# A change to a kernel

A Trainium2 kernel in raw Bass. Each change is traced through the code before it is run; then its result is given, and at the end why.

## The inputs

From the reference program:

~~~python
D_MODEL = 1024
BATCH = 1
SEQ = 256
DEPTH = 1
CHUNK = 64
HEAD_DIM = 64
N_HEADS_SB = 4
N_HEADS_CH = 8
CONV_CH = 256
CONV_WIDTH = 3
N_PREV_CHUNKS = 8
BAND = (N_PREV_CHUNKS + 1) * CHUNK
REL_CLIP = 128
Q_BLOCK = 128
D_SB = N_HEADS_SB * HEAD_DIM
D_CH = N_HEADS_CH * HEAD_DIM
D_MIX = D_SB + D_CH + CONV_CH
D_IN = 3 * D_SB + 3 * D_CH + 3 * CONV_CH
N_OUT_GROUPS = D_MIX // HEAD_DIM
D_FF = ((8 * D_MODEL // 3 + 255) // 256) * 256
EPS = 1e-6
GMLP_WIDTH = 768
GMLP_GROUPS = 4
GMLP_GROUP_DIM = GMLP_WIDTH // GMLP_GROUPS
GMLP_CHUNK = 128
HEADS_PER_GROUP = 4
DILATED_GROUPS = ((128, 1), (512, 4), (2048, 16))
N_ATTN_GROUPS = 3
N_ATTN_HEADS = N_ATTN_GROUPS * HEADS_PER_GROUP
ATTN_WIDTH = N_ATTN_HEADS * HEAD_DIM
ATTN_OUT_WIDTH = HEADS_PER_GROUP * HEAD_DIM
ATTN_BLOCK = 128
ROPE_THETA = 500000.0
ROT_DIM = HEAD_DIM // 4
N_BRANCHES = 2
IN_WIDTH = 2 * GMLP_WIDTH + 3 * ATTN_WIDTH + N_BRANCHES * D_MODEL
D_FF_2 = 2816
_drawn_inputs = setup_inputs
def setup_inputs(seed=0):
    out = dict(first_inputs(seed))
    for name, value in second_inputs(seed + 1).items():
        if name != "x":
            out[name + "_2"] = value
    return out
def setup_inputs(seed=0):
    import zlib
    import numpy as np
    out = dict(_drawn_inputs(seed))
    spreads = {}
    factors = {'q_norm_w': 4.219,
     'k_norm_w': 5.337,
     'out_norm_w': 3.388,
     'ffn_norm_w': 4.665,
     'mix_norm_g_2': 7.198,
     'gmlp_norm_g_2': 27.676,
     'ffn_norm_g_2': 16.537,
     'conv_b_2': 47.222,
     'final_norm_g_2': 8.111,
     'b_spatial_2': 3.419}
    for name, (base, spread) in spreads.items():
        noise = np.random.default_rng([zlib.crc32(name.encode()), seed]).standard_normal(out[name].shape)
        drawn = base * np.exp(spread * noise) if base else spread * noise
        out[name] = __import__('jax').numpy.asarray(drawn.astype(out[name].dtype))
    for name, factor in factors.items():
        out[name] = (out[name] * factor).astype(out[name].dtype)
    return out
~~~

## The kernel

This version passes the check below. Parts that the changes do not touch are left out, as marked.

~~~python
from contextlib import ExitStack
import numpy as np
import concourse.bass as bass
from concourse import mybir
F32 = mybir.dt.float32
F32R = mybir.dt.float32r
I32 = mybir.dt.int32
ALU = mybir.AluOpType
ACT = mybir.ActivationFunctionType
AX = mybir.AxisListType
P = 128
T = 256
TT = T // P
D = 1024
KT = D // P
HD = 64
EPS = 1e-6
NEG = -1e30
UNIT = 16 * P
# ... lines 20 to 23 left out
RING = 3
LEAD = 160
D_SB, D_CH, D_CV = 256, 512, 256
H_SB, H_CH = D_SB // HD, D_CH // HD
# ... lines 28 to 35 left out
ATT = NG * HG * HD
ROT = 16
ROPE_THETA = 500000.0
# ... lines 39 to 45 stand in the diff
JOBS2 += [(f"gu{j}", "f", (j,)) for j in range(3)]
BANKS2 = {name: (0, 1) for name, kind, _ in JOBS2 if kind == "p"}
BANKS2.update({name: ((0, 1), (2, 3))[i % 2] for i, name in enumerate(n for n, kind, _ in JOBS2 if kind == "f")})
# ... lines 49 to 54 left out
U_OUT1 = U_IN1 + len(IN1)
U_FF1 = U_OUT1 + KT // 2
# ... lines 57 to 70 left out
for _name, _n in (("out_norm", KT), ("ffn_norm", KT), ("mix_norm", KT), ("ffn_norm2", KT),
                  ("gmlp_norm", GMLP // P), ("q_norm", 1), ("k_norm", 1), ("conv1", 6),
                  ("conv2", 8 * FF_STEPS)):
    COLS[_name] = _at
    _at += _n
# ... lines 76 to 82 stand in the diff
STATS_BANK = (2, 7, 2, 7)
PLAN = {b: [] for b in range(8)}
PLAN[0] = [("in1", "kb"), ("in1", "qa"), ("in1", "va"), ("in1", "xc"), ("out1", 0)]
PLAN[1] = [("in1", "kb"), ("in1", "ka"), ("za", 0), ("in1", "gc"), ("out1", 1)]
PLAN[2] = [("stats", 0), ("tqb", 0), ("pvb", 0), ("ty", 0), ("out1", 2)]
PLAN[3] = [("tqb", 1), ("za", 1), ("pvb", 1), ("out1", 3)]
PLAN[4] = [("tkb", 0)] + [("sb", _h) for _h in range(0, H_CH, 2)] + [("aa", 0), ("ty", 2)]
# ... lines 90 to 96 stand in the diff
    if _kind == "p":
        for _b in BANKS2[_name]:
            PLAN[_b].append(("in2", _name))
PLAN[2] += [("up1", _i) for _i in range(FF_STEPS)] + [("stats", 2)]
for _g in range(NG):
    PLAN[2].append(("tq", _g))
    PLAN[3].append(("tk", _g))
for _f in range(KT):
    PLAN[4 + _f % 4].append(("down1", _f))
# ... lines 106 to 154 left out
def two_pi_parts():
    parts, rest = [], 2 * np.pi
    for _ in range(3):
        bits = 10 - int(np.floor(np.log2(rest)))
        part = float(np.floor(rest * 2.0 ** bits) / 2.0 ** bits)
# ... lines 160 to 162 left out
def build(nc, A, out):
    with ExitStack() as ctx:
        def sb(name, shape, dt=F32, scope=ctx):
            return scope.enter_context(nc.sbuf_tensor(name, shape, dt))
        def sem(name):
            return ctx.enter_context(nc.semaphore(name))
        raw = [sb(f"raw{s}", [P, UNIT]) for s in range(RING)]
        whi = [sb(f"whi{s}", [P, UNIT], F32R) for s in range(RING)]
        wlo = [sb(f"wlo{s}", [P, UNIT], F32R) for s in range(RING)]
# ... lines 172 to 175 left out
        yx = sb("yx", [P, KT, 2, T], F32R)
        hh, hl = hx[:, :, 0, :], hx[:, :, 1, :]
        yh, yl = yx[:, :, 0, :], yx[:, :, 1, :]
# ... lines 179 to 185 left out
        after = sb("after", [P, P], F32R)
# ... lines 187 to 192 left out
        s1 = ExitStack()
        mask_sb = sb("mask_sb", [P, 3, P], scope=s1)
        v_a = sb("v_a", [P, TT, D_SB], scope=s1)
        qkv_b = sb("qkv_b", [P, TT, 3 * D_CH], scope=s1)
        qTa = sb("qTa", [P, 2, T], scope=s1)
        kTa = sb("kTa", [P, 2, T], scope=s1)
        qTb = sb("qTb", [P, 4, T], scope=s1)
        kTb = sb("kTb", [P, 4, T], scope=s1)
        relb = sb("relb", [P, H_CH, 3 * P], scope=s1)
        Z = sb("Z", [P, H_SB, 3 * P], scope=s1)
        E = sb("E", [P, H_SB, 3 * P], scope=s1)
        S1 = sb("S1", [P, 2, 3 * P], scope=s1)
        PT1 = sb("PT1", [P, 2, 3 * P], scope=s1)
        Y = sb("Y", [P, TT, D_SB + D_CH + D_CV], scope=s1)
# ... lines 207 to 212 stand in the diff
        G = sb("G", [P, FF_K, 2, T], F32R, scope=sg)
        sg.close()
        sp_ = ExitStack()
        PT2 = sb("PT2", [P, PT_BLOCKS * P], scope=sp_)
        rtmp = sb("rtmp", [P, 4, TT * 2 * HG * 8], scope=sp_)
        sp_.close()
# ... lines 219 to 224 stand in the diff
        qT2 = sb("qT2", [P, NG, 2, T], scope=s2)
        kT2 = sb("kT2", [P, NG, 2, T], scope=s2)
        ga = sb("ga", [P, 2, T], scope=s2)
# ... lines 228 to 232 left out
        sm = ExitStack()
        mi = sb("mi", [P, 3 * P], I32, scope=sm)
        mj = sb("mj", [P, 3 * P], I32, scope=sm)
        sm.close()
        sa = ExitStack()
        S2 = sb("S2", [P, HG, NG, 3 * P], scope=sa)
        mask2 = sb("mask2", [P, NG, 3 * P], scope=sa)
        sa.close()
        xt = sb("xt", [P, TT, D], scope=s2)
        final_gain = sb("final_gain", [P, D], scope=s2)
        s2.close()
        cv = sq[:, 0:2, :]
# ... lines 245 to 251 stand in the diff
        bank = [psum[:, b, :] for b in range(8)]
        piece_loaded = [sem(f"piece_loaded{q}") for q in range(len(PIECES))]
        first_hi, piece_hi, piece_lo = sem("first_hi"), sem("piece_hi"), sem("piece_lo")
        unit_loaded = [sem(f"unit_loaded{s}") for s in range(RING)]
        unit_hi, unit_lo, unit_used = sem("unit_hi"), sem("unit_lo"), sem("unit_used")
        psum_full = [sem(f"psum_full{b}") for b in range(8)]
        psum_free = [sem(f"psum_free{b}") for b in range(8)]
        x_loaded = [sem(f"x_loaded{c}") for c in range(len(X_CHUNKS))]
        cols_loaded, bias_loaded = sem("cols_loaded"), sem("bias_loaded")
        wsp_loaded, bsp_loaded, pos_loaded = sem("wsp_loaded"), sem("bsp_loaded"), sem("pos_loaded")
        wsp_masked = sem("wsp_masked")
        h_hi, h_lo = sem("h_hi"), sem("h_lo")
        squares, folded, r_ready = sem("squares"), sem("folded"), sem("r_ready")
        sq_hi, sq_lo = sem("sq_hi"), sem("sq_lo")
        consts, mask_iota, mask_mod, masks2_done = sem("consts"), sem("mask_iota"), sem("mask_mod"), sem("masks2_done")
        pool_order, act_order, dve_order = sem("pool_order"), sem("act_order"), sem("dve_order")
        side_ready, gate_side, up_side = sem("side_ready"), sem("gate_side"), sem("up_side")
        x_done, qk_sq = sem("x_done"), sem("qk_sq")
        stats_b, root_b, qk_normed = sem("stats_b"), sem("root_b"), sem("qk_normed")
        z_soft, z_sp, z_w = sem("z_soft"), sem("z_sp"), sem("z_w")
        signs, z_hi, z_lo = sem("signs"), sem("z_hi"), sem("z_lo")
# ... lines 273 to 278 stand in the diff
        rope_in, rope_ready, q2_ready = sem("rope_in"), sem("rope_ready"), sem("q2_ready")
        s2_max, s2_exp, p2_normed = sem("s2_max"), sem("s2_exp"), sem("p2_normed")
        gates_done = sem("gates_done")
        gv_sq, gv_root, gv_normed, gv_act = sem("gv_sq"), sem("gv_root"), sem("gv_normed"), sem("gv_act")
        gu_in, u_done = sem("gu_in"), sem("u_done")
        ya_ready, ya_hi, ya_lo, yb_hi = sem("ya_ready"), sem("ya_hi"), sem("ya_lo"), sem("yb_hi")
        merged, m_hi, m_lo = sem("merged"), sem("m_hi"), sem("m_lo")
        gain_loaded, final_sq, final_part = sem("gain_loaded"), sem("final_sq"), sem("final_part")
        final_root, final_r, rest_ready = sem("final_root"), sem("final_r"), sem("rest_ready")
        out_ready, stored = sem("out_ready"), sem("stored")
# ... lines 289 to 292 left out
        def col(name, j=0):
            if name == "attn_norm":
                return attn_gain[:, j:j + 1]
            return cols[:, COLS[name] + j:COLS[name] + j + 1]
        def full(eng, b, what):
            if (b, what) in END_UNIT:
                eng.wait_ge(unit_used, END_UNIT[b, what] + 1)
            else:
                eng.wait_ge(psum_full[b], full_count(b, what))
        def free(eng, b, what):
            if use(b, what):
                eng.wait_ge(psum_free[b], use(b, what))
        def freed(eng, b, what):
            eng.wait_ge(psum_free[b], use(b, what) + 1)
# ... lines 307 to 318 left out
        def y_scr(i):
            return sq[:, 4 + 2 * (i % 2):6 + 2 * (i % 2), :]
# ... lines 321 to 358 left out
        def _(pool):
            n = 0
            def done(ins):
                nonlocal n
                n += 1
                ins.then_inc(pool_order, 1)
                pool.wait_ge(pool_order, n)
            done(pool.memset(ones[:], 1.0))
            done(pool.memset(ident[:], 0.0))
            done(pool.affine_select(out=ident[:], in_=ident[:], compare_op=ALU.not_equal, fill=1.0, base=0,
                                    pattern=[[-1, P]], channel_multiplier=1))
# ... lines 370 to 375 stand in the diff
                                   base=0, pattern=[[1, P]], channel_multiplier=-1)
            done(pool.memset(hc[:, :, 0:2], 0.0))
            pool.memset(small[:, 0:1], 0.0).then_inc(consts, 1)
            pool.wait_ge(bias_loaded, 16)
            pool.memset(relb[0:HD, :, HD:P], NEG)
            pool.memset(relb[0:HD, :, 2 * P + HD:3 * P], NEG).then_inc(consts, 1)
# ... lines 382 to 395 left out
        def _(act):
            n_order = [0]
            def done(ins):
                n_order[0] += 1
                ins.then_inc(act_order, 1)
                act.wait_ge(act_order, n_order[0])
            def split(u):
# ... lines 403 to 408 left out
                act.copy(whi[s][:], raw[s][:]).then_inc(unit_hi, 1)
            def split_piece(q):
                u, a, b = PIECES[q]
                act.wait_ge(unit_loaded[u % RING] if b == UNIT else piece_loaded[q], 16)
                act.copy(whi[u % RING][:, a:b], raw[u % RING][:, a:b]).then_inc(unit_hi if b == UNIT else piece_hi, 1)
            def h_high(gain, k, h=hh):
                act.activation(h[:, k, :], x[:, k, :], ACT.Copy, scale=col(gain, k)).then_inc(h_hi, 1)
            def root_table():
                act.activation(spare[:], ident[:, 0:1], ACT.Sqrt)
            def square2(b):
                act.activation(sq[:, 2 * b:2 * b + 2, :], x[:, 2 * b:2 * b + 2, :], ACT.Square).then_inc(squares, 1)
            def root(n):
                b = STATS_BANK[n]
                full(act, b, ("stats", n))
                act.activation(rb[:], bank[b][:, 0:T], ACT.Sqrt, bias=EPS, scale=(-1.0 if n else 1.0) / D)\
                   .then_inc(psum_free[b], 1)
            def squares_high(n):
                act.wait_ge(folded, n + 1)
                act.copy(sq_parts[n][:, 0, :], sq[:, 0, :]).then_inc(sq_hi, 1)
            def evac_tokens(blk, name, t, dst):
                b = job_banks(blk, name)[t]
                full(act, b, (("in1", "in2")[blk - 1], name))
                act.activation(dst, bank[b][:], ACT.Copy, scale=rcol[:, t:t + 1]).then_inc(psum_free[b], 1)
# ... lines 432 to 445 left out
            def tiles_of(u, U, k, what, done0, gain, h):
                for f in ends_in(u, U, k):
# ... lines 448 to 450 left out
                    act.activation(sq[:, f, :], x[:, f, :], ACT.Square).then_inc(squares, 1)
# ... lines 452 to 454 left out
            def out2_square(f):
                act.activation(sq[:, f, :], x[:, f, :], ACT.Square).then_inc(squares, 1)
# ... lines 457 to 472 left out
            act.activation(qgain[:], col("q_norm"), ACT.Copy, scale=HD ** -0.5).then_inc(act_order, 1)
# ... lines 474 to 476 left out
            def b_exp(h):
                act.wait_ge(s1_max, h + 1)
                for t in range(TT):
                    c = slice(0, P) if t == 0 else slice(P, 3 * P)
                    ins = act.activation(S1[:, h % 2, c], S1[:, h % 2, c], ACT.Exp,
                                         bias=small[:, 64 + 2 * h + t:65 + 2 * h + t],
                                         accum_out=small[:, 80 + 2 * h + t:81 + 2 * h + t])
                ins.then_inc(s1_exp, 1)
            def b_evac_pt(h):
# ... lines 486 to 488 left out
                act.copy(PT1[:, h % 2, :], bank[6 + h % 2][:, 0:3 * P]).then_inc(psum_free[6 + h % 2], 1)
            def b_gains(j):
                for r in range(2):
                    b, tile = 2 + 2 * j + r, (qTb, kTb)[j]
                    full(act, b, (("tqb", r), ("tkb", r))[j])
                    act.activation(tile[:, 2 * r:2 * r + 2, :], bank[b][:], ACT.Copy,
                                   scale=(qgain[:], col("k_norm"))[j]).then_inc(psum_free[b], 1)
            def b_square(j):
                if j:
                    act.wait_ge(stats_b, 1)
                act.activation(qk_scr, qkv_b[:, :, j * D_CH:(j + 1) * D_CH], ACT.Square).then_inc(qk_sq, 1)
            def b_root(j):
                act.wait_ge(stats_b, j + 1)
                act.activation(small[:, 32 + 16 * j:48 + 16 * j], small[:, 16 * j:16 * j + 16], ACT.Sqrt, bias=EPS,
                               scale=1.0 / HD).then_inc(root_b, 1)
            def y_square(i):
                scr = y_scr(i)
                if i >= 2:
                    act.wait_ge(y_sq, i - 1)
                if i < 2:
# ... lines 509 to 517 stand in the diff
                        ins = act.activation(scr[:, t, :], bank[7][:, t * UF:(t + 1) * UF], ACT.Square,
                                             scale=rcol[:, t:t + 1])
                    ins.then_inc(y_squared, 1)
            def y_rms(i):
                act.wait_ge(y_sq, i + 1)
                act.activation(small[:, 128 + 8 * i:136 + 8 * i], small[:, 96 + 8 * i:104 + 8 * i], ACT.Sqrt, bias=EPS,
                               scale=1.0 / HD).then_inc(y_root, 1)
            def y_high(i):
                full(act, TY[i], ("ty", i))
                for j in range(2):
# ... lines 528 to 533 stand in the diff
            for n in range(1, len(IN1)):
                if n == 2:
                    root(0)
# ... lines 537 to 553 left out
                    split(6)
                    b_gains(0)
                    b_root(1)
# ... lines 557 to 562 stand in the diff
                if n == 6:
                    evac_tokens(1, "vb", 1, qkv_cols("vb", 1))
                    split(8)
# ... lines 566 to 583 left out
                if n == 9:
# ... lines 585 to 587 left out
                    ins.then_inc(psum_free[0], 1)
# ... lines 589 to 593 left out
                    act.activation(E[:], E[:], ACT.Ln, bias=1.0).then_inc(z_soft, 1)
                if n == 10:
# ... lines 596 to 599 left out
                    act.copy(Eh[:], E[:]).then_inc(z_hi, 1)
                    split(U_OUT1)
                    y_rms(0)
                if n == 11:
                    split(U_OUT1 + 1)
                    freed(act, 0, ("in1", "xc"))
                    for f in range(2):
                        act.activation(cv[:, f, :], hc[:, f, 2:T + 2], ACT.Copy, scale=col("conv1", 3 * f + 2))\
                           .then_inc(cv_tap, 1)
                    y_square(1)
                    y_rms(1)
                    y_high(0)
                    for i in range(3):
                        freed(act, AA[i], ("aa", i))
                    act.activation(E[:], Z[:], ACT.Exp).then_inc(z_w, 1)
            split(U_OUT1 + 2)
# ... lines 616 to 628 stand in the diff
                freed(act, b, ("out1", b))
                h_high("ffn_norm", 2 * b)
                h_high("ffn_norm", 2 * b + 1)
# ... lines 632 to 636 left out
            def ff_high(blk, i):
                act.wait_ge(g_prod, 1 + FF_STEPS * blk + i)
                act.copy(G[:, 2 * i:2 * i + 2, 0, :], ua[:]).then_inc(g_hi, 1)
            def ff(blk, U, n):
                up = ("up1", "up2")[blk]
                gate = ("gate1", "gate2")[blk]
                def newest_tap(i):
                    act.wait_ge(gate_scaled, i + 1)
                    for j in range(2):
                        c = 8 * i + 4 * j
                        ins = act.activation(ga[:, j, :], ac[:, j, 2:T + 2], ACT.Identity, bias=col("conv2", c + 3),
                                             scale=col("conv2", c + 2))
                    ins.then_inc(gate_tap, 1)
                for i in range(FF_STEPS):
# ... lines 651 to 656 left out
                    act.copy(side[:], psum[:, 0:2, T:2 * T]).then_inc(gate_side, 1)
# ... lines 658 to 663 left out
                    act.copy(us[:], psum[:, 2:4, T:2 * T]).then_inc(up_side, 1)
# ... lines 665 to 673 left out
                    if blk == 1 and 2 <= i < 6:
                        j = i - 2
                        full(act, 4 + j, ("xt", j))
                        act.copy(xt[:, j % 2, j // 2 * WIDE:(j // 2 + 1) * WIDE], bank[4 + j][:]).then_inc(psum_free[4 + j], 1)
# ... lines 678 to 698 left out
            def evac_pt2(r):
                if r:
                    full(act, 7, ("o2", 0))
                for i in range(PT_BANKS):
                    w = min(4 * P, (PT_BLOCKS - 4 * i) * P)
                    full(act, 2 + i, ("pt2", r, i))
                    act.copy(PT2[:, 4 * P * i:4 * P * i + w], bank[2 + i][:, 0:w]).then_inc(psum_free[2 + i], 1)
            def yb_high(r):
                full(act, 7, ("o2", r))
                act.copy(yh[:, 6 + r, :], bank[7][:, r * T:(r + 1) * T]).then_inc(yb_hi, 1)
            for n, (name, kind, part) in enumerate(IN2):
# ... lines 710 to 719 left out
                if n in (3, 5, 7):
                    g = (n - 3) // 2
                    full(act, 2, ("tq", g))
                    act.activation(qT2[:, g, :, :], bank[2][:], ACT.Copy, scale=HD ** -0.5).then_inc(psum_free[2], 1)
                    full(act, 3, ("tk", g))
                    act.copy(kT2[:, g, :, :], bank[3][:]).then_inc(psum_free[3], 1)
# ... lines 726 to 730 left out
                if n == 15:
                    act.wait_ge(gv_sq, 1)
                    act.activation(small[:, 2:4], small[:, 0:2], ACT.Sqrt, bias=EPS, scale=1.0 / GMLP).then_inc(gv_root, 1)
                if kind == "f":
                    side_half(name, 0)
                    if n in (17, 21):
                        j = 1 if n == 17 else 0
                        act.wait_ge(gu_in, 1 if n == 17 else 2)
                        act.activation(gates[:, j, :, :], gates[:, j, :, :], ACT.Sigmoid).then_inc(gates_done, 1)
# ... lines 740 to 743 left out
                if part == 1:
# ... lines 745 to 748 left out
                    elif name == "vg":
                        for t in range(TT):
                            full(act, t, ("in2", name))
                            act.activation(v2[:, t, WIDE:ATT], bank[t][:, 0:UF], ACT.Copy, scale=rcol[:, t:t + 1])
                            act.activation(vg[:, t, 0:UF], bank[t][:, UF:WIDE], ACT.Copy, scale=rcol[:, t:t + 1])\
                               .then_inc(psum_free[t], 1)
# ... lines 755 to 759 left out
            for j in range(3):
                act.wait_ge(ya_ready, j + 1)
                act.copy(yh[:, 2 * j:2 * j + 2, :], uT[:, 2 * j:2 * j + 2, :]).then_inc(ya_hi, 1)
            split(U_WA + 1)
            split(U_WA + 2)
            split(U_OUT2)
            for b in range(4):
                if b == 2:
# ... lines 768 to 774 stand in the diff
                split(u + 2)
                for g in range(max(f - 1, 0), f + 1):
                    out2_tile(g)
# ... lines 778 to 799 left out
            def final_out(t):
                act.wait_ge(final_part, t + 1)
                act.wait_ge(final_sq, 3 + 2 * t)
                act.activation(root_out[:, t:t + 1], ss[:, 2 + t:3 + t], ACT.Sqrt, bias=root_in[:, t:t + 1],
                               scale=1.0 / D).then_inc(final_root, 1)
# ... lines 805 to 811 left out
            scr = side[:].rearrange("p j t -> p (j t)")
            freed(act, 1, ("rest2", 1))
            act.activation(scr[:, 0:CUT], xt[:, 1, WIDE:WIDE + CUT], ACT.Square, accum_out=ss_part).then_inc(final_sq, 1)
            freed(act, 0, ("rest2", 0))
            act.activation(scr[:, CUT:WIDE], xt[:, 1, WIDE + CUT:D], ACT.Square, accum_out=ss[:, 3:4]).then_inc(final_sq, 1)
            final_out(1)
        @block.vector
        def _(dve):
            n_order = [0]
            def done(ins):
                n_order[0] += 1
                ins.then_inc(dve_order, 1)
                dve.wait_ge(dve_order, n_order[0])
            def split(u):
# ... lines 826 to 829 left out
                dve.tensor_tensor(wlo[s][:], raw[s][:], whi[s][:], ALU.subtract).then_inc(unit_lo, 1)
# ... lines 831 to 932 left out
            def b_norm(j):
# ... lines 934 to 937 left out
                dve.tensor_tensor(v, v, bc(r.rearrange("p (t h) -> p t h", t=TT), 3, HD), ALU.mult).then_inc(qk_normed, 1)
            def evac_one(name, dst, scale, rows):
                b = BANKS1[name][0]
                full(dve, b, ("in1", name))
                dve.scalar_tensor_tensor(dst, bank[b][:].rearrange("p (j t) -> p j t", j=2), scale, bc(rows, 1, 2),
                                         ALU.mult, ALU.mult).then_inc(psum_free[b], 1)
            def b_max(h):
# ... lines 945 to 953 left out
                ins.then_inc(psum_free[4 + h % 2], 1)
# ... lines 955 to 957 left out
            def heads_out(q):
# ... lines 959 to 963 left out
                dve.tensor_tensor(Y[:, :, c:c + 4 * HD].rearrange("p t (h d) -> p h t d", d=HD),
                                  bank[b][:].rearrange("p (h t d) -> p h t d", h=4, t=TT),
                                  bc(r.rearrange("p (h t) -> p h t", t=TT), 3, HD), ALU.mult)\
                   .then_inc(psum_free[b], 1)
# ... lines 968 to 991 left out
            def y_sums(i):
                dve.wait_ge(y_squared, i + 1)
                dve.tensor_reduce(small[:, 96 + 8 * i:104 + 8 * i], y_scr(i).rearrange("p t (h d) -> p t h d", d=HD), AX.X,
                                  ALU.add).then_inc(y_sq, 1)
            def y_norm(i):
                c = OUT1[i] * UF
                r = small[:, 128 + 8 * i:136 + 8 * i]
# ... lines 999 to 1005 stand in the diff
                rows = bc(r.rearrange("p (t h) -> p t h", t=TT), 3, HD)
# ... lines 1007 to 1015 stand in the diff
                    f = 2 * OUT1[i] + j
# ... lines 1017 to 1022 stand in the diff
                    for f in range(2):
                        ins = dve.scalar_tensor_tensor(cv[:, f, :], hc[:, f, tap:tap + T], col("conv1", 3 * f + tap),
                                                       cv[:, f, :], ALU.mult, ALU.add)
                    done(ins)
            def log_weights(i):
                full(dve, AA[i], ("aa", i))
                z = Z[:, 2 * i:2 * i + 2, 0:T] if i < 2 else Z[:, :, T:T + P]
                dve.tensor_tensor(z, z, bank[AA[i]][:].rearrange("p (h q) -> p h q", h=(2, 2, 4)[i]), ALU.add)\
                   .then_inc(psum_free[AA[i]], 1)
            split(3)
            for n in range(1, len(IN1)):
# ... lines 1034 to 1053 left out
                if n == 8:
# ... lines 1055 to 1058 left out
                    for h in range(H_SB):
                        full(dve, ZA[h], ("za", h))
                        dve.tensor_tensor(Z[:, h, :], bank[ZA[h]][:, 0:3 * P], mask_sb[:], ALU.add)\
                           .then_inc(psum_free[ZA[h]], 1)
# ... lines 1063 to 1067 left out
                if n == 10:
# ... lines 1069 to 1072 left out
                    dve.scalar_tensor_tensor(E[:], Z[:], 0.0, E[:], ALU.max, ALU.add).then_inc(z_sp, 1)
                    y_sums(0)
                    dve.wait_ge(z_hi, 1)
                    dve.tensor_tensor(El[:], E[:], Eh[:], ALU.subtract).then_inc(z_lo, 1)
# ... lines 1077 to 1079 left out
                if n == 11:
                    full(dve, 0, ("in1", "xc"))
                    freed(dve, 1, ("in1", "gc"))
                    dve.tensor_tensor(hc[:, :, 2:T + 2], g_in, bank[0][:].rearrange("p (j t) -> p j t", j=2), ALU.mult)\
                       .then_inc(psum_free[0], 1)
# ... lines 1085 to 1087 left out
                    y_sums(1)
                    freed(dve, PVB[1], ("pvb", 1))
                    y_norm(1)
# ... lines 1091 to 1108 stand in the diff
                    dve.tensor_tensor(x[:, 2 * b:2 * b + 2, :], x[:, 2 * b:2 * b + 2, :], bank[b][:], ALU.add)\
                       .then_inc(psum_free[b], 1)
                if b >= 1:
# ... lines 1112 to 1124 left out
            def gate_sum(blk, i):
# ... lines 1126 to 1128 left out
                dve.tensor_tensor(ga[:], psum[:, 0:2, 0:T], side[:], ALU.add).then_inc(psum_free[0], 1)
# ... lines 1130 to 1144 left out
            def up_sum(blk, i):
# ... lines 1146 to 1148 left out
                dve.tensor_tensor(ua[:], psum[:, 2:4, 0:T], us[:], ALU.add).then_inc(psum_free[2], 1)
# ... lines 1150 to 1298 left out
            for b in range(3):
                dve.wait_ge(ya_hi, b + 1)
                dve.tensor_tensor(yl[:, 2 * b:2 * b + 2, :], uT[:, 2 * b:2 * b + 2, :], yh[:, 2 * b:2 * b + 2, :],
                                  ALU.subtract).then_inc(ya_lo, 1)
# ... lines 1303 to 1305 left out
            for i, b in enumerate(WB_BANKS):
                full(dve, b, ("wb", i))
                dve.tensor_tensor(gates[:, 1, 2 * i:2 * i + 2, :], gates[:, 1, 2 * i:2 * i + 2, :], bank[b][:],
                                  ALU.mult).then_inc(psum_free[b], 1)
                freed(dve, b, ("wb", i))
            def merge(b):
                g0 = gates[:, 0, 2 * b:2 * b + 2, :]
                full(dve, 4 + b, ("wa", b))
                dve.tensor_tensor(g0, g0, bank[4 + b][:], ALU.mult).then_inc(psum_free[4 + b], 1)
                freed(dve, 4 + b, ("wa", b))
                dve.tensor_tensor(g0, g0, gates[:, 1, 2 * b:2 * b + 2, :], ALU.add).then_inc(merged, 1)
# ... lines 1317 to 1323 stand in the diff
            merge(1)
            merged_low(0)
            merge(2)
# ... lines 1327 to 1357 left out
            def final_add(j):
# ... lines 1359 to 1361 left out
                dve.scalar_tensor_tensor(xt[:, t, c], bank[4 + j][:], rcol[:, t:t + 1], xt[:, t, c], ALU.mult, ALU.add)\
                   .then_inc(psum_free[4 + j], 1)
# ... lines 1364 to 1367 left out
            for u in range(U_DOWN2, N_UNITS):
                split(u + 2)
                if u == U_DOWN2 + 6:
# ... lines 1371 to 1376 left out
                    dve.tensor_scalar(root_in, ss[:, 0:2], 1.0 / D, EPS, ALU.mult, ALU.add).then_inc(final_part, 1)
            def final_scale(t):
# ... lines 1379 to 1381 left out
                dve.reciprocal(root_out[:, t:t + 1], root_out[:, t:t + 1]).then_inc(final_r, 1)
                dve.wait_ge(dve_order, n_order[0])
# ... lines 1384 to 1402 left out
        def _(pe):
            def transpose(out_, in_):
                return pe.transpose(out_, in_, ident[:])
            def three(dst, stat, mov, first, last, **kw):
                pe.matmul(dst, stat[0], mov[0], start=first, stop=False, **kw)
                pe.matmul(dst, stat[0], mov[1], start=False, stop=False, **kw)
                return pe.matmul(dst, stat[1], mov[0], start=False, stop=last, **kw)
# ... lines 1410 to 1508 left out
            def out_k_unit(u, src, first, last):
# ... lines 1510 to 1513 left out
                for kk, f in steps:
# ... lines 1515 to 1522 left out
                    if last and kk == 1 and f % 2 and f < KT - 1:
                        ins.then_inc(psum_full[b], 1)
# ... lines 1525 to 1527 left out
            def narrow_units(U, banks, what, n_k, src, arrived=None):
                for at in range(KT * n_k):
# ... lines 1530 to 1544 left out
                    elif k == n_k - 1 and f % 2:
                        ins.then_inc(psum_full[b], 1)
            def wide_units(U, what, n_k, src, arrived):
                for at in range(KT * n_k):
# ... lines 1549 to 1561 left out
                    elif k == n_k - 1:
                        ins.then_inc(psum_full[b], 1)
            def out2_units():
                for u in range(U_OUT2, U_FF2):
# ... lines 1566 to 1569 left out
                    for k, j in steps:
                        b, w = 4 + (f0 + j) % 4, slice((j * KT + k) * P, (j * KT + k + 1) * P)
                        if k == 0:
# ... lines 1573 to 1579 stand in the diff
            def stats(n):
                b = STATS_BANK[n]
                free(pe, b, ("stats", n))
# ... lines 1583 to 1591 left out
                ins.then_inc(psum_full[b], 1)
            def turn_b(j):
                pe.wait_ge(qk_normed, j + 1)
                for r in range(4):
# ... lines 1596 to 1601 left out
                    if r % 2:
                        ins.then_inc(psum_full[b], 1)
            def logits_a(r):
# ... lines 1605 to 1607 left out
                for s in range(2):
                    for i in range(2):
                        h, rows = 2 * r + i, slice(HD * i, HD * i + HD)
# ... lines 1611 to 1614 left out
                        else:
                            pe.matmul(bank[b][:, T:T + P], kTa[rows, r, P:T], qTa[rows, r, P:T], start=True, stop=True)\
                              .then_inc(psum_full[b], 1)
            def after_a():
                pe.wait_ge(signs, 1)
                pe.wait_ge(z_lo, 1)
                for i in range(2):
# ... lines 1622 to 1624 left out
                    for j, e in enumerate((Eh, El)):
                        pe.matmul(sums, after[:], e[:, hs, 0:T], start=j == 0, stop=False, skip_group_check=True)
                        ins = pe.matmul(sums[:, :, P:T], minus[:], e[:, hs, T:T + P], start=False, stop=j == 1,
                                        skip_group_check=True)
                    ins.then_inc(psum_full[b], 1)
                free(pe, AA[2], ("aa", 2))
                for j, e in enumerate((Eh, El)):
                    ins = pe.matmul(bank[AA[2]][:].rearrange("p (h q) -> p h q", h=H_SB), after[:], e[:, :, T:T + P],
                                    start=j == 0, stop=j == 1)
                ins.then_inc(psum_full[AA[2]], 1)
# ... lines 1635 to 1647 stand in the diff
                        freed(pe, 2 + b, ("tqb", b))
                        freed(pe, 4 + b, ("tkb", b))
                for t in range(TT):
                    for i in range(2):
                        b, rows = 4 + i, slice(HD * i, HD * i + HD)
                        if t == 0:
                            free(pe, b, ("sb", 2 * r + i))
                            pe.matmul(bank[b][:, 0:P], qTb[rows, r, 0:P], kTb[rows, r, 0:P], start=True, stop=True)
                        else:
                            pe.matmul(bank[b][:, P:3 * P], qTb[rows, r, P:T], kTb[rows, r, :], start=True, stop=True)\
                              .then_inc(psum_full[b], 1)
            def turn_p(h):
# ... lines 1660 to 1664 left out
                ins.then_inc(psum_full[b], 1)
            def values_b(h):
                b = PVB[h // 4]
                freed(pe, 6 + h % 2, ("ptb", h))
                if h % 4 == 0:
                    free(pe, b, ("pvb", h // 4))
                v = [qkv_b[:, s, 2 * D_CH + h * HD:2 * D_CH + (h + 1) * HD] for s in range(2)]
                c = (h % 4) * 2 * HD
                p = PT1[:, h % 2, :]
                pe.matmul(bank[b][:, c:c + HD], p[:, 0:P], v[0], start=True, stop=True)
                pe.matmul(bank[b][:, c + HD:c + 2 * HD], p[:, P:T], v[0], start=True, stop=False)
                pe.matmul(bank[b][:, c + HD:c + 2 * HD], p[:, T:T + P], v[1], start=False, stop=True)\
                  .then_inc(psum_full[b] if h % 4 == 3 else pv_done, 1)
            def turn_y(i):
                b, c = TY[i], OUT1[i] * UF
# ... lines 1680 to 1686 stand in the diff
                        ins = transpose(bank[b][:, j * T + t * P:j * T + (t + 1) * P],
                                        Y[:, t, c + j * P:c + (j + 1) * P])
                ins.then_inc(psum_full[b], 1)
            def turn_conv():
                freed(pe, 7, ("in1", "gb"))
                for t in range(TT):
                    for f in range(2):
                        ins = transpose(bank[7][:, t * UF + f * P:t * UF + (f + 1) * P], cv[:, f, t * P:(t + 1) * P])
# ... lines 1695 to 1701 stand in the diff
                if n == 2:
                    stats(0)
                if n in (4, 5):
# ... lines 1705 to 1708 left out
                if n == 8:
                    for r in range(H_SB // 2):
                        logits_a(r)
                if n == 11:
                    turn_y(0)
# ... lines 1714 to 1724 stand in the diff
            pe.wait_ge(consts, 1)
            first_unit(0)
            first_unit(1)
            for n, (name, kind, part) in enumerate(IN1):
                if kind == "p" and n >= 2:
                    pair_unit(n, 1, name, part)
                elif kind == "n":
                    narrow_unit(n, 1, name)
                elif kind == "t":
# ... lines 1734 to 1746 left out
            def ff(blk, U, n, src):
# ... lines 1748 to 1750 left out
                for i in range(FF_STEPS):
                    if i == 0:
                        waits = [lambda j=j: before(j) for j in range(4)]
                    else:
                        waits = [lambda: free(pe, 0, (gate, i)), lambda: None, lambda: free(pe, 2, (up, i)), lambda: None]
# ... lines 1756 to 1763 left out
            def turn_x(j):
# ... lines 1765 to 1768 left out
                ins.then_inc(psum_full[b], 1)
            def down2_units():
# ... lines 1771 to 1774 left out
                for u in range(U_DOWN2, N_UNITS - 2):
                    ready(u)
                    for i, (k, half) in enumerate(down2_blocks(u)):
                        for t in range(TT):
# ... lines 1779 to 1785 left out
                            elif k == FF_K - 1:
                                ins.then_inc(psum_full[4 + 2 * half + t], 1)
# ... lines 1788 to 1815 left out
            def scores2(g):
                freed(pe, 2, ("tq", g))
                freed(pe, 3, ("tk", g))
                for r in range(HG // 2):
                    for t in range(TT):
                        for h in (2 * r, 2 * r + 1):
                            rows, b = slice(HD * (h % 2), HD * (h % 2) + HD), 4 + h
# ... lines 1823 to 1828 left out
            def values2(r):
# ... lines 1830 to 1832 left out
                for g in range(NG):
                    for s in range(TT):
                        for i in range(2):
                            h, rows, at = 2 * r + i, slice(HD * i, HD * (i + 1)), (9 * i + 3 * g + 2 * s) * P
# ... lines 1837 to 1966 left out
~~~

## The check

Each version is built for the chip and then run in the instruction-level simulator with its race detector on. The run must end, and the outputs must be finite and agree with the reference within bounds. A version can fail by a data race, a semaphore race, a deadlock, NaN or inf, wrong values, a read of memory that it has not written, or a refusal by the build. The simulator fills memory that was never written with NaN and refuses most reads of bytes that still belong to an earlier tile.

## Change 1, to the kernel above

~~~diff
--- before.py
+++ after.py
@@ -39,7 +39,7 @@
 JOBS1 = [("qb", "p", (3, 4)), ("kb", "p", (5, 6)), ("vb", "p", (7, 8)), ("qa", "n", (0,)), ("ka", "n", (1,)),
          ("va", "t", (2,)), ("gc", "n", (10,)), ("xc", "n", (11,)), ("gb", "n", (9,))]
 BANKS1 = {"qb": (6, 7), "kb": (0, 1), "vb": (6, 7), "qa": (0,), "ka": (1,), "va": (0,), "gc": (1,), "xc": (0,), "gb": (7,)}
-OUT1 = (1, 2, 0, 3)
+OUT1 = (1, 2, 3, 0)
 JOBS2 = [(f"qk{g}", "p", (6 + g, 9 + g)) for g in range(NG)]
 JOBS2 += [("v01", "p", (12, 13)), ("vg", "p", (14, 3)), ("gv", "p", (4, 5))]
 JOBS2 += [(f"gate{j}", "f", (19 + j if j < 4 else 11 + j,)) for j in range(8)]
@@ -76,7 +76,7 @@
 N_COLS = _at
 ZA = (1, 3, 6, 7)
 AA = (4, 5, 6)
-TY = (2, 6, 4, 6)
+TY = (2, 6, 4)
 PVB = (2, 3)
 PT_BLOCKS = 2 * NG * 3
 PT_BANKS = (PT_BLOCKS + 3) // 4
@@ -90,7 +90,7 @@
 PLAN[5] = [("tkb", 1)] + [("sb", _h) for _h in range(1, H_CH, 2)] + [("aa", 1), ("pva", 0)]
 for _b in (6, 7):
     PLAN[_b] = [("in1", "qb"), ("in1", "vb"), ("ptb", _b - 6), ("ptb", _b - 4), ("za", _b - 4), ("ptb", _b - 2), ("ptb", _b)]
-PLAN[6] += [("aa", 2), ("ty", 1), ("ty", 3)]
+PLAN[6] += [("aa", 2), ("ty", 1), ("ysum", 0)]
 PLAN[7] += [("in1", "gb"), ("tcv", 0), ("stats", 1)]
 PLAN[0] += [("gate1", _i) for _i in range(FF_STEPS)]
 for _name, _kind, _ in JOBS2:
@@ -207,6 +207,7 @@
         hc = sb("hc", [P, 2, T + 2], scope=s1)
         Eh = sb("Eh", [P, H_SB, 3 * P], F32R, scope=s1)
         El = sb("El", [P, H_SB, 3 * P], F32R, scope=s1)
+        pairs = sb("pairs", [P, P], F32R, scope=s1)
         s1.close()
         sg = ExitStack()
         sb("before_G", [P, LEAD], scope=sg)
@@ -219,6 +220,11 @@
         s2 = ExitStack()
         sb("before_gates", [P, LEAD], scope=s2)
         gates = sb("gates", [P, 2, KT, T], scope=s2)
+        sx = ExitStack()
+        sb("before_mx", [P, 8], scope=sx)
+        mx = sb("mx", [P, KT, 2, T], F32R, scope=sx)
+        mh, ml = mx[:, :, 0, :], mx[:, :, 1, :]
+        sx.close()
         qk2 = sb("qk2", [P, TT, WIDE], scope=s2)
         v2 = sb("v2", [P, TT, ATT], scope=s2)
         vg = sb("vg", [P, TT, GMLP], scope=s2)
@@ -245,7 +251,8 @@
         g_in = sq[:, 2:4, :]
         rb2 = side[:, 0, :]
         sq_parts = (None, yx[:, 0, :, :], yx[:, 0, :, :], hx[:, 0, :, :])
-        minus_f, after_f = E[:, 0, 0:P], E[:, 0, P:2 * P]
+        minus_f, after_f, pairs_f = E[:, 0, 0:P], E[:, 0, P:2 * P], E[:, 1, 0:P]
+        ysq = yx[:, 6:8, :, :]
         uT = sq
         xg = sq[:].rearrange("p k t -> p (k t)").rearrange("p (t d) -> p t d", t=TT)
         psum = ctx.enter_context(nc.psum_tensor("psum", [P, 8, 512], F32))
@@ -273,6 +280,7 @@
         s1_max, s1_exp = sem("s1_max"), sem("s1_exp")
         pv_done = sem("pv_done")
         y_squared, y_sq, y_root = sem("y_squared"), sem("y_sq"), sem("y_root")
+        ysq_hi, ysq_lo, y_gained, y_ready = sem("ysq_hi"), sem("ysq_lo"), sem("y_gained"), sem("y_ready")
         y_normed, y_hi, cv_tap = sem("y_normed"), sem("y_hi"), sem("cv_tap")
         gate_scaled, gate_tap, gate_in, gate_act = sem("gate_scaled"), sem("gate_tap"), sem("gate_in"), sem("gate_act")
         g_prod, g_hi, g_lo = sem("g_prod"), sem("g_hi"), sem("g_lo")
@@ -370,6 +378,9 @@
             done(pool.memset(minus_f, -1.0))
             done(pool.affine_select(out=after_f, in_=minus_f, compare_op=ALU.is_ge, fill=0.0, base=0,
                                     pattern=[[-1, P]], channel_multiplier=1))
+            done(pool.memset(pairs_f, 0.0))
+            done(pool.memset(pairs_f[0:HD, 0:HD], 1.0))
+            done(pool.memset(pairs_f[HD:P, HD:P], 1.0))
             done(pool.memset(mask_sb[:], 0.0))
             for j in (0, 2):
                 pool.affine_select(out=mask_sb[:, j, :], in_=mask_sb[:, j, :], compare_op=ALU.is_gt, fill=NEG,
@@ -509,9 +520,6 @@
                     freed(act, PVB[i], ("pvb", i))
                     c = OUT1[i] * UF
                     act.activation(scr, Y[:, :, c:c + UF], ACT.Square).then_inc(y_squared, 1)
-                elif i == 2:
-                    full(act, 5, ("pva", 0))
-                    act.activation(scr, bank[5][:], ACT.Square).then_inc(y_squared, 1)
                 else:
                     full(act, 7, ("tcv", 0))
                     for t in range(TT):
@@ -528,6 +536,23 @@
                     f = 2 * OUT1[i] + j
                     act.activation(yh[:, f, :], bank[TY[i]][:, j * T:(j + 1) * T], ACT.Copy, scale=col("out_norm", f))\
                        .then_inc(y_hi, 1)
+            def stick_square():
+                full(act, 5, ("pva", 0))
+                act.activation(y_scr(3), bank[5][:].rearrange("p (j t) -> p j t", j=2), ACT.Square).then_inc(act_order, 1)
+                n_order[0] += 1
+                act.wait_ge(act_order, n_order[0])
+                act.copy(ysq[:, 0, :, :], y_scr(3)).then_inc(ysq_hi, 1)
+            def stick_root():
+                full(act, 6, ("ysum", 0))
+                act.activation(y_scr(3), bank[6][:].rearrange("p (j t) -> p j t", j=2), ACT.Sqrt, bias=EPS, scale=1.0 / HD)\
+                   .then_inc(psum_free[6], 1)
+            def stick_high():
+                for j in range(2):
+                    if j:
+                        freed(act, 5, ("pva", 0))
+                    else:
+                        act.wait_ge(y_gained, 1)
+                    act.copy(yh[:, j, :], y_scr(3)[:, j, :]).then_inc(y_hi, 1)
             def qkv_cols(name, t):
                 c = ("qb", "kb", "vb").index(name) * D_CH
                 return qkv_b[:, t, c:c + D_CH]
@@ -557,6 +582,7 @@
                 if n == 5:
                     split(7)
                     act.copy(minus[:], minus_f)
+                    act.copy(pairs[:], pairs_f)
                     act.copy(after[:], after_f).then_inc(signs, 1)
                     b_gains(1)
                     evac_tokens(1, "vb", 0, qkv_cols("vb", 0))
@@ -616,13 +642,13 @@
             root_table()
             y_high(1)
             y_square(2)
+            stick_square()
             y_rms(2)
             split(U_OUT1 + 3)
             y_high(2)
-            y_square(3)
-            y_rms(3)
+            stick_root()
             split(U_FF1)
-            y_high(3)
+            stick_high()
             split(U_FF1 + 1)
             root_table()
             for b in range(4):
@@ -768,7 +794,7 @@
                     split(U_OUT2 + 1)
                 act.wait_ge(merged, b + 1)
                 for k in ((slice(2 * b, 2 * b + 2),) if b < 3 else (slice(6, 7), slice(7, 8))):
-                    act.copy(hh[:, k, :], gates[:, 0, k, :]).then_inc(m_hi, 1)
+                    act.copy(mh[:, k, :], gates[:, 0, k, :]).then_inc(m_hi, 1)
             root_table()
             for u in range(U_OUT2, U_FF2 - 2):
                 f = 2 * (u - U_OUT2)
@@ -999,7 +1025,7 @@
                 dve.wait_ge(y_root, i + 1)
                 done(dve.reciprocal(r, r))
                 part = Y[:, :, c:c + UF].rearrange("p t (h d) -> p t h d", d=HD)
-                if i == 3:
+                if i == 2:
                     for t in range(TT):
                         ins = dve.tensor_scalar(r[:, 4 * t:4 * t + 4], r[:, 4 * t:4 * t + 4], rcol[:, t:t + 1], None, ALU.mult)
                     done(ins)
@@ -1007,9 +1033,8 @@
                 if i < 2:
                     dve.tensor_tensor(part, part, rows, ALU.mult).then_inc(y_normed, 1)
                 else:
-                    b = (5, 7)[i - 2]
-                    dve.tensor_tensor(part, bank[b][:].rearrange("p (t h d) -> p t h d", t=TT, d=HD), rows, ALU.mult)\
-                       .then_inc(psum_free[b], 1)
+                    dve.tensor_tensor(part, bank[7][:].rearrange("p (t h d) -> p t h d", t=TT, d=HD), rows, ALU.mult)\
+                       .then_inc(psum_free[7], 1)
             def y_low(i):
                 dve.wait_ge(y_hi, 2 * i + 2)
                 for j in range(2):
@@ -1017,6 +1042,18 @@
                     ins = dve.scalar_tensor_tensor(yl[:, f, :], bank[TY[i]][:, j * T:(j + 1) * T], col("out_norm", f),
                                                    yh[:, f, :], ALU.mult, ALU.subtract)
                 ins.then_inc(psum_free[TY[i]], 1)
+            def stick_low_squares():
+                dve.wait_ge(ysq_hi, 1)
+                dve.tensor_tensor(ysq[:, 1, :, :], y_scr(3), ysq[:, 0, :, :], ALU.subtract).then_inc(ysq_lo, 1)
+            def stick_reciprocal(j):
+                freed(dve, 6, ("ysum", 0))
+                done(dve.reciprocal(y_scr(3)[:, j, :], y_scr(3)[:, j, :]))
+            def stick_gain(j):
+                dve.scalar_tensor_tensor(y_scr(3)[:, j, :], bank[5][:, j * T:(j + 1) * T], col("out_norm", j),
+                                         y_scr(3)[:, j, :], ALU.mult, ALU.mult).then_inc(psum_free[5] if j else y_gained, 1)
+            def stick_low(j):
+                dve.wait_ge(y_hi, 7 + j)
+                dve.tensor_tensor(yl[:, j, :], y_scr(3)[:, j, :], yh[:, j, :], ALU.subtract).then_inc(y_ready, 1)
             def conv_older():
                 dve.wait_ge(cv_tap, 2)
                 for tap in (1, 0):
@@ -1091,18 +1128,22 @@
                     y_low(0)
                     split(U_OUT1 + 1)
             conv_older()
-            y_low(1)
             full(dve, 7, ("in1", "gb"))
             dve.tensor_tensor(cv, cv, bank[7][:].rearrange("p (j t) -> p j t", j=2), ALU.mult).then_inc(psum_free[7], 1)
             split(U_OUT1 + 2)
+            y_low(1)
             y_sums(2)
+            stick_low_squares()
             y_norm(2)
             split(U_OUT1 + 3)
             y_low(2)
-            y_sums(3)
-            y_norm(3)
+            stick_reciprocal(0)
+            stick_gain(0)
+            stick_reciprocal(1)
+            stick_low(0)
+            stick_gain(1)
+            stick_low(1)
             split(U_FF1)
-            y_low(3)
             for b in range(5):
                 if b < 4:
                     full(dve, b, ("out1", b))
@@ -1317,7 +1358,7 @@
             def merged_low(b):
                 for i, k in enumerate((slice(2 * b, 2 * b + 2),) if b < 3 else (slice(6, 7), slice(7, 8))):
                     dve.wait_ge(m_hi, b + i + 1)
-                    dve.tensor_tensor(hl[:, k, :], gates[:, 0, k, :], hh[:, k, :], ALU.subtract).then_inc(m_lo, 1)
+                    dve.tensor_tensor(ml[:, k, :], gates[:, 0, k, :], mh[:, k, :], ALU.subtract).then_inc(m_lo, 1)
             dve.wait_ge(gates_done, 2)
             merge(0)
             split(U_OUT2)
@@ -1573,7 +1614,7 @@
                             free(pe, b, ("out2", f0 + j))
                         if f0 == 0 and j == 0:
                             pe.wait_ge(m_lo, k // 2 + 1 if k < KT - 1 else 5)
-                        ins = three(bank[b][:, 0:T], (whi[s][:, w], wlo[s][:, w]), (hh[:, k, :], hl[:, k, :]),
+                        ins = three(bank[b][:, 0:T], (whi[s][:, w], wlo[s][:, w]), (mh[:, k, :], ml[:, k, :]),
                                     k == 0, k == KT - 1)
                         if k == KT - 1:
                             ins.then_inc(unit_used if j else psum_full[b], 1)
@@ -1635,13 +1676,20 @@
             def values_a():
                 pe.wait_ge(z_w, 1)
                 free(pe, 5, ("pva", 0))
-                for h in range(H_SB):
-                    v = [v_a[:, s, h * HD:(h + 1) * HD] for s in range(2)]
-                    pe.matmul(bank[5][:, h * HD:(h + 1) * HD], E[:, h, 0:P], v[0], start=True, stop=True)
-                    dst = bank[5][:, D_SB + h * HD:D_SB + (h + 1) * HD]
-                    pe.matmul(dst, E[:, h, P:T], v[0], start=True, stop=False)
-                    ins = pe.matmul(dst, E[:, h, T:T + P], v[1], start=False, stop=True)
+                for r in range(H_SB // 2):
+                    for s in range(2):
+                        for i in range(2):
+                            h, rows, q = 2 * r + i, slice(HD * i, HD * (i + 1)), slice(s * T, T + s * P)
+                            ins = pe.matmul(bank[5][rows, r * T + s * P:(r + 1) * T], v_a[:, s, h * HD:(h + 1) * HD],
+                                            E[:, h, q], start=s == 0, stop=s == 1, skip_group_check=True)
                 ins.then_inc(psum_full[5], 1)
+            def stick_sums():
+                pe.wait_ge(ysq_lo, 1)
+                free(pe, 6, ("ysum", 0))
+                for j in range(2):
+                    ins = pe.matmul(bank[6][:].rearrange("p (j t) -> p j t", j=2), pairs[:], ysq[:, j, :, :], start=j == 0,
+                                    stop=j == 1)
+                ins.then_inc(psum_full[6], 1)
             def scores_b(r):
                 if r == 0:
                     for b in range(2):
@@ -1680,7 +1728,7 @@
                 if i < 2:
                     pe.wait_ge(y_normed, i + 1)
                 else:
-                    freed(pe, (5, 7)[i - 2], (("pva", 0), ("tcv", 0))[i - 2])
+                    freed(pe, 7, ("tcv", 0))
                 free(pe, b, ("ty", i))
                 for j in range(2):
                     for t in range(TT):
@@ -1695,7 +1743,10 @@
                 ins.then_inc(psum_full[7], 1)
             def out_unit(n):
                 m = OUT1[n]
-                freed(pe, TY[n], ("ty", n))
+                if n < 3:
+                    freed(pe, TY[n], ("ty", n))
+                else:
+                    pe.wait_ge(y_ready, 2)
                 out_k_unit(U_OUT1 + n, lambda kk: yx[:, 2 * m + kk, :, :], n == 0, n == 3)
             def halfway(u):
                 n = u - U_IN1
@@ -1714,11 +1765,10 @@
                 if u == U_OUT1:
                     turn_y(1)
                     values_a()
+                    turn_conv()
                 if u == U_OUT1 + 1:
                     turn_y(2)
-                    turn_conv()
-                if u == U_OUT1 + 2:
-                    turn_y(3)
+                    stick_sums()
             pe.wait_ge(pool_order, 1)
             for _ in range(WARM_UP):
                 pe.matmul(bank[7][:, 0:P], ones[:], ones[:], start=True, stop=True)
~~~

### Trace

1. The hunks in order.
- `OUT1` becomes (1, 2, 3, 0): conv group third, stick group (Y columns 0 to 255) last.
- `TY` loses its fourth entry; `PLAN[6]` ends with ("ysum", 0) in place of ("ty", 3).
- New F32R tile `pairs`. New `mx` in a scope closed before `qk2`, so it overlays the tiles after `gates`.
- `pairs_f` = E[:, 1, 0:P]; `ysq = yx[:, 6:8, :, :]`.
- Semaphores `ysq_hi`, `ysq_lo`, `y_gained`, `y_ready`.
- Pool builds `pairs_f`; ACT copies it.
- ACT: `y_square` loses its bank 5 branch; new `stick_square`, `stick_root`, `stick_high`; tail reordered; the merged high part goes to `mh`.
- DVE: `y_norm(2)` now handles conv; new stick_* helpers; tail reordered; the merged low part goes to `ml`.
- PE: `out2_units` reads `mh`/`ml`; `values_a` writes bank 5 transposed; new `stick_sums` on bank 6; `turn_conv` moves into unit U_OUT1's halfway, `stick_sums` follows `turn_y(2)`; `out_unit(3)` waits `y_ready` 2.

2. Constants. `pairs_f` is zeroed, then two 64x64 blocks are set to one, each under `done`, which waits for completion. ACT copies it beside `minus_f` at n == 5, and the softplus use of E comes much later. The exact wait before that copy is left out. `signs` is incremented after the `pairs` copy, and `after_a` waits for it on PE, so `stick_sums` sees `pairs` written.

3. `values_a`. r=0, s=0, i=0: output bank[5][0:64, 0:256], stationary v_a[:, 0, 0:64], moving E[:, 0, 0:256], start. s=1: columns 128:256, moving E[:, 0, 256:384], start False. i=1 uses partitions 64:128, other quadrants. At r=1, s=0 the start clears the written bits of the whole bank in those quadrants, as the Trainium skill's PSUM page states, but r=0 is already complete and data is kept. r=1, s=1 adds onto columns 384:512, whose bits were set by its own s=0. The products match the removed ones, transposed. Legal and right.

4. Bank 5 readers. ACT's `stick_square` waits `full(act, 5, ("pva", 0))`. DVE's `stick_gain(0)` comes after `freed(dve, 6, ("ysum", 0))`, which ACT raises in `stick_root`, after its bank 5 read completed (`act_order` wait). No collision.

5. Does `stick_square` overwrite y_scr(3) = sq[:, 6:8] while `y_sums(1)` still reads it as y_scr(1)? ACT's `y_rms(1)` waits `y_sq` 2 earlier on that queue. Closed. y_scr(2) is sq[:, 4:6], disjoint.

6. Head sums. `stick_sums` waits `ysq_lo` 1 and bank 6 free, which `y_low(1)` gives. On DVE `y_low(1)` precedes `stick_low_squares`. Two matmuls, j=0 reading `ysq[:, 0, :, :]` and j=1 reading `ysq[:, 1, :, :]`, each 512 columns into one bank. Count and shapes agree.

7. Who else uses those bytes? `ysq[:, 0]` is yx[:, 6, 0:2, :], `ysq[:, 1]` is yx[:, 7, 0:2, :]. With the new order `y_high(2)` has f = 2 * OUT1[2] + j = 6, 7, and writes `yh[:, 6, :]` = yx[:, 6, 0, :] and `yh[:, 7, :]` = yx[:, 7, 0, :]. `y_low(2)` writes yx[:, 6, 1, :] and yx[:, 7, 1, :]. So the conv output overwrites the squares. Is it held until `stick_sums` has read them?

8. ACT's tail: `y_square(2)`, `stick_square()`, `y_rms(2)`, `split(U_OUT1 + 3)`, `y_high(2)`, `stick_root()`. The only wait in `y_high(2)` is `full(act, TY[i], ("ty", i))`, bank 4. `turn_y(2)` raises `psum_full[4]` on its last transpose. PE's halfway of U_OUT1 + 1 is `turn_y(2)` and then `stick_sums()`: the increment belongs to an instruction issued before both reads. The wait that would cover the reads, `full(act, 6, ("ysum", 0))`, sits in `stick_root`, after `y_high(2)`.

9. Could other waits order it? `y_rms(2)` waits `y_sq` 3, from DVE's `y_sums(2)`, before `stick_low_squares`. `split(U_OUT1 + 3)` reuses the ring slot of U_OUT1 (RING 3); its waits are left out, but the slot's last reader is unit U_OUT1, before the halfway of U_OUT1 + 1. The END_UNIT route in `full` concerns results signalled by `unit_used`; `turn_y` signals `psum_full[b]`. Nothing printed orders the write after the reads. PE completes matmuls in order, but that lets the transposes signal while the two `stick_sums` matmuls are still streaming, j=1 last. DVE's `y_low(2)` waits only `y_hi` 6, so it has the same gap.

10. The write-before-write side is ordered: `turn_y(2)` needs tcv freed by DVE's `y_norm(2)`, which follows `stick_low_squares` in its queue, itself after `ysq_hi`. Only the PE reads are unprotected.

11. Stick tail. `stick_gain(0)` raises `y_gained`, ACT copies and raises `y_hi` to 7; `stick_low(0)` waits 7. `stick_gain(1)` frees bank 5, ACT's j=1 copy raises `y_hi` 8, `stick_low(1)` waits 8, and `y_ready` reaches 2. Six increments come before from i = 0 to 2. No cycle. `turn_conv` waits for gb freed, which DVE does before `y_low(1)`; nothing there needs PE's later work.

12. `mx` is 16384 bytes after a 32-byte pad; `qk2`, `v2` and `vg` (4096 + 6144 + 6144 bytes, taking WIDE as 512) cover 16384, so it reaches 32 bytes into `qT2`. Those tiles were consumed by earlier attention and gating stages, whose results feed the merge; some of those waits are left out. No fault shown.

13. Weighing. No printed line shows a hang or a build refusal. The unordered pair in steps 7 to 9, ACT writing yx[:, 6:8, 0, :] against PE reading `ysq`, exists on every schedule since no wait covers it, and is met before any output could be compared. The race detector is expected to report a data race there.

Verdict before the run: it fails with a data race (chance of passing: 6 in 100).

### Result

The version failed with a data race.

~~~text
RaceCondition: Single-core race (core 0)
WRITE(yx) without proper synchronization with prior op READ(yx) which is PE instruction #638, but this WRITE is only synchronized with PE instructions through #637.
Prior Instruction I-3513 :  PE Matmult wait:S[psum_free6]>=9 out=[dt.float32@psum_set+3072:[[4096, 128], [1, 512]]] in=[dt.float32r@yx_set+3072:[[4096, 128], [1, 512]], dt.float32r@pairs_set:[[128, 128], [1, 128]]] start_tensor_calc=True stop_tensor_calc=False tile_size=(128, 128) tile_position=(0, 0) 
Current Instruction I-572 : ACT Activation wait:S[psum_full4]>=7 out=[dt.float32r@yx_set+3072:[[4096, 128], [1, 256]]] in=[dt.float32@psum_set+2048:[[4096, 128], [1, 256]], 0, dt.float32@cols_set+6:[[134, 128], [1, 1]], 0] func=ActivationFunctionType.Copy  update:S[y_hi]++1
~~~

## Trying a fix

Steps 7 to 9 found this race. PE #638 is the j=0 matmul of `stick_sums`, reading `ysq[:, 0, :, :]`; ACT's I-572 is `y_high(2)` writing `yh[:, 6, :]`, covered only through #637, the last `turn_y(2)` transpose. Running `stick_root` first supplies its bank 6 wait.

~~~diff
--- before.py
+++ after.py
@@ -646,6 +646,6 @@
             y_rms(2)
             split(U_OUT1 + 3)
+            stick_root()
             y_high(2)
-            stick_root()
             split(U_FF1)
             stick_high()
~~~

The bank 6 increment sits on the j=1 matmul, so both reads precede ACT's writes; `y_low(2)` inherits that order through `y_hi` 6. No count moves. `stick_sums` needs `ysq_lo`, `y_low(1)` and `turn_y(2)`, none of which needs `y_high(2)`, so no cycle appears. The remaining risk is a hidden fault in the tail or in `mx` over `qk2`, `v2`, `vg` and the start of `qT2`, where some waits are left out. Chance of passing: 83 in 100.

The patched version passed the check.

The run confirms that the order cures the race, with every line of the change kept and `mx` over its tiles raising no fault; the patched version was not run on a chip. Since `stick_root` comes first on ACT's queue, `y_high(2)` is issued only after both sums have completed; it now also follows the square root, which the race did not require. Putting only `full(act, 6, ("ysum", 0))` ahead of `y_high(2)` would likely serve too, but was not run. Where the forecast spoke of `mx`, it said that some waits are left out.

## Why change 1 failed

The rule is in the code and the message: a semaphore raised by one PE instruction covers nothing issued after it. Before the change no head squares lay in `yx[:, 6:8]`, which `y_high(3)` filled, so that write had no such reader to wait for. The squares that `sq_parts` keeps in `yx` lie in `yx[:, 0, :, :]`.

The Trainium skill's architecture page calls unsynchronised access to one memory by independent engines a real hazard. A chip could therefore sum convolution values instead of squares. Whether the timing does so is not run.

The trace in hindsight. Steps 7 to 9 decided it: the overlap at `yx[:, 6:8]`, then the wait on bank 4, which ends before both matmuls of `stick_sums`.

Step 9 leaned on unseen waits in `split(U_OUT1 + 3)` and on the unprinted `END_UNIT`; the printed `wait:S[psum_full4]>=7` and the missing order settle both. The same gap claimed for `y_low(2)` was not reported by itself; the patched version closes it as well, through `y_hi`. Step 12 rested partly on left-out waits; the patched version keeps `mx` there and passes.

To carry over. When scratch borrows slices of a buffer that another stage fills, check that each write which reuses those slices is ordered after the completion of every scratch reader, by a wait on the last reader or by any chain that follows it. An increment on an instruction issued before a reader does not give that order. A change of an index order such as `OUT1` can change which write meets the scratch.
